# A change to a kernel

A Trainium2 kernel in raw Bass. Each change is traced through the code before it is run; then its result is given, and at the end why.

## The inputs

From the reference program:

~~~python
D_MODEL = 1024
BATCH = 1
SEQ = 256
DEPTH = 2
DEC_BATCH = 8
DEC_SEQ = 4
PAST_LEN = 1024
PAGE_SIZE = 128
HEAD_DIM = 64
N_HEADS_A = D_MODEL // (2 * HEAD_DIM)
N_HEADS_B = D_MODEL // (2 * HEAD_DIM)
W_A = N_HEADS_A * HEAD_DIM
W_B = N_HEADS_B * HEAD_DIM
MIX_WIDTH = W_A + W_B
SPLITS = (W_A, 2 * W_A, 3 * W_A, 3 * W_A + W_B, 3 * W_A + 2 * W_B)
DILATED_BRANCHES = ((128, 1), (512, 4), (2048, 16))
MAX_WINDOW = 2048
Q_BLOCK = 128
D_FF = 2816
N_EXPERTS = 8
TOP_K = 2
D_FF_EXPERT = 3584
N_DENSE = (DEPTH + 1) // 2
N_MOE = DEPTH // 2
DEEPNORM_ALPHA = (2 * DEPTH) ** 0.25
DEEPNORM_BETA = (8 * DEPTH) ** -0.25
SB_BIAS_INIT = -7.0
LN_EPS = 1e-5
RMS_EPS = 1e-6
kernel_name = 'hybrid_dilated_stickbreaking_decode_step'
~~~

The reference program's inputs, by name, type and shape:

~~~text
x_prompt: float32 [1, 256, 1024]
x_sample: float32 [8, 4, 1024]
cache_sb_k: float32 [2, 80, 128, 8, 64]
cache_sb_v: float32 [2, 80, 128, 8, 64]
cache_swa_k: float32 [2, 8, 1024, 8, 64]
cache_swa_v: float32 [2, 8, 1024, 8, 64]
page_table: int32 [8, 8]
w_in: float32 [2, 1024, 3072]
sb_bias: float32 [2, 8]
g_mix_a: float32 [2, 512]
g_mix_b: float32 [2, 512]
w_o: float32 [2, 1024, 1024]
ln_mix_g: float32 [2, 1024]
ln_mix_b: float32 [2, 1024]
ln_ffn_g: float32 [2, 1024]
ln_ffn_b: float32 [2, 1024]
w_gate: float32 [1, 1024, 2816]
w_up: float32 [1, 1024, 2816]
w_down: float32 [1, 2816, 1024]
w_router: float32 [1, 1024, 8]
we_gate: float32 [1, 8, 1024, 3584]
we_up: float32 [1, 8, 1024, 3584]
we_down: float32 [1, 8, 3584, 1024]
~~~

## The kernel

This version passes the check below. Parts that the changes do not touch are left out, as marked.

~~~python
from contextlib import ExitStack
import numpy as np
import concourse.bass as bass
from concourse import mybir
F32 = mybir.dt.float32
I32 = mybir.dt.int32
ALU = mybir.AluOpType
ACT = mybir.ActivationFunctionType
AX = mybir.AxisListType.X
P = 128
D = 1024
KD = D // P
SEQ, NS, DEC = 256, 8, 4
LAYERS = 2
HEADS, HD = 8, 64
HP = HEADS // 2
WID = HEADS * HD
PAST, PAGE = 1024, 128
PAGES = PAST // PAGE
SAMPLE = NS * DEC
ROWS = (P, P, SAMPLE)
T = len(ROWS)
TOK = SEQ + SAMPLE
FF, FFE, EXPERTS = 2816, 3584, 8
CH = 512
FPC = CH // P
SLOT = KD * CH
NSLOT = 7
TOP_K = 2
ITEM = 128
PASSES = -(-TOK // ITEM)
ITEMS = TOP_K * TOK // ITEM + EXPERTS
SPARSE = 512
SWA_TILES = 5
SWA_KEYS = SWA_TILES * P
KTILES = PAGES + SWA_TILES
GSEQ = P // SAMPLE
GROUPS = NS // GSEQ
SCALE = HD ** -0.5
ALPHA = (2 * LAYERS) ** 0.25
LN_EPS, RMS_EPS = 1e-5, 1e-6
BIG = 1e34
NEG = -1e30
BRANCHES = ((128, 1), (512, 4), (2048, 16))
def position_tables():
    def ln_count(dist):
        n = sum((dist % d == 0) & (dist <= w) for w, d in BRANCHES)
        return np.where((dist >= 0) & (n > 0), np.log(np.maximum(n, 1)), NEG)
# ... lines 49 to 62 left out
    def by_group(a):
        a = a.transpose(2, 0, 1, 3, 4).reshape(GROUPS, P, SAMPLE)
        return a.transpose(1, 0, 2)
    tok = np.arange(P)[:, None, None] + P * np.arange(T)[None, :, None]
    one = np.ones((1, 1, EXPERTS))
    tabs = {
        "distance": dist, "ln_branches": ln_count(dist), "strict_mask": np.where(dist > 0, 0.0, NEG),
        "past_bias": np.tile(past.reshape(HEADS * DEC, SWA_KEYS), (P // (HEADS * DEC), 1)),
# ... lines 71 to 73 left out
        == np.arange(SAMPLE)[None, None, :],
# ... lines 75 to 82 left out
class Steps:
    def __init__(self, eng, sem):
        self.eng, self.sem, self.n, self.base = eng, sem, 0, None
    def value(self):
        return self.n if self.base is None else self.base + self.n
    def go(self, ins):
        self.n += 1
        ins.then_inc(self.sem, 1)
    def did(self, ins):
        self.go(ins)
        self.eng.wait_ge(self.sem, self.value())
PROJ_SLOTS = ((2, 3, 4, 5, 6, 0), (6, 1, 0, 2, 3, 4))
WO_SLOTS = ((1, 0), (1, 0))
CYCLE = ((2, 3, 4, 5, 6, 1, 0), (2, 3, 4, 5, 6, 1, 0))
DENSE_CHUNKS = [(c, min(FPC, FF // P - FPC * c)) for c in range(-(-FF // CH))]
DENSE_F = FF // P
DOWN_WHOLE = len(DENSE_CHUNKS) - 2
MOE_CHUNKS = FFE // CH
MOE_F = FFE // P
UNITS_Q, UNITS_KV = FPC, T
PROJ_UNITS = 2 * UNITS_Q + 4 * UNITS_KV
def attention_order():
    heads = {s: [2 * s, 2 * s + 1] for s in range(GSEQ)}
    heads.update({5: [8, 9, 10], 6: [11, 12, 13], 7: [14, 15]})
    steps = []
    woven = {(5, 4): [("turn", 0), ("value", 0)], (6, 0): [("value", 1)], (6, 8): [("value", 2)],
             (7, 6): [("value", 3)], (7, 9): [("select", 0)]}
    for s in range(NS):
        mine = heads.get(s, [])
        gap = {2: 6, 3: 4}.get(len(mine))
        for j in range(KTILES):
            if mine and j % gap == 0 and 0 < j // gap <= len(mine):
                steps.append(("probs", mine[j // gap - 1]))
            steps += woven.get((s, j), [])
            steps.append(("key", s, j))
            if mine and j % gap == 0 and j // gap < len(mine):
                steps.append(("score", mine[j // gap]))
        if s % GSEQ == GSEQ - 1:
            steps.append(("weigh", s // GSEQ))
    steps += [("turn", 1)] + [("value", s) for s in range(4, NS)] + [("select", 1)]
    return steps
ORDER = attention_order()
HEAD_ORDER = [(1, h) for h in range(HEADS)] + [(0, h) for h in range(HEADS)]
UNITS_OF = {"key": 1, "probs": 1, "turn": 4}
UNIT_AT, ATT_UNITS = {}, 0
for _step in ORDER:
    UNIT_AT[_step] = ATT_UNITS
    ATT_UNITS += UNITS_OF.get(_step[0], 0)
VALUES_AT = [0] * GSEQ + [1, 0] * (GSEQ // 2)
LAST_THERE = [max((x for x in range(s) if VALUES_AT[x] == VALUES_AT[s]), default=None) for s in range(NS)]
HALF = PAGES // 2
OUT_UNITS = 2 * (NS + GROUPS)
def out_unit(L, s):
    return OUT_UNITS * L + 2 * (s + s // GSEQ)
ITEM_LOADS = 3 * MOE_CHUNKS
def hybrid_decode_step(nc, ins, outs):
    y_p, y_s, sbk_p, sbv_p, sbk_s, sbv_s, swk_p, swv_p, swk_s, swv_s = outs
    ctx = ExitStack()
    with ctx:
        def sb(name, shape, dt=F32):
            return ctx.enter_context(nc.sbuf_tensor(name, shape, dt))
        def sem(name):
            return ctx.enter_context(nc.semaphore(name))
        ring = sb("ring", [P, NSLOT * SLOT])
        xT = sb("xT", [P, KD * TOK])
# ... lines 148 to 156 left out
        sb_probT = sb("sb_probT", [P, PAGES + 1, P])
        swa_probT = sb("swa_probT", [P, SWA_TILES + 1, P])
        own_head = sb("own_head", [P, HEADS])
        token_of = sb("token_of", [P, GROUPS, SAMPLE])
# ... lines 161 to 165 left out
        dstat = sb("dstat", [P, 4])
        pages = sb("pages", [1, NS * PAGES], I32)
        plan = sb("plan", [1, ITEMS + 2], I32)
        psum = ctx.enter_context(nc.psum_tensor("psum", [P, 8 * CH], F32))
        def bank(b, n=1):
            return psum[:, b * CH:(b + n) * CH]
        xTv = xT[:, :].rearrange("p (k t) -> p k t", k=KD)
        kv = kv_or_h[:, 0:T * 4 * WID].rearrange("p (t g f) -> p t g f", t=T, g=4)
# ... lines 174 to 178 left out
        probs = xT[:, 0:PAST + SAMPLE]
        keeps = xT[:, PAST + SAMPLE:2 * (PAST + SAMPLE) + 1]
        own_o = keeps[:, 0:2 * WID].rearrange("p (m d) -> p m d", m=2)
        att, att_at = ring[:, 2 * SLOT:7 * SLOT], [0]
        def take_att(*shape):
            n = int(np.prod(shape))
            v = att[:, att_at[0]:att_at[0] + n]
            att_at[0] += n
            assert att_at[0] <= 5 * SLOT
            return v.rearrange("p (a b) -> p a b", b=shape[-1]) if len(shape) > 1 else v
        k_half = [take_att(PAGES // 2, WID) for _ in range(3)]
        k_swa = take_att(SWA_TILES, WID)
        v_sb = [take_att(PAGES, WID), att[:, 0:PAGES * WID].rearrange("p (a b) -> p a b", b=WID)]
        v_swa = [take_att(SWA_TILES, WID), k_swa]
        kstage = take_att(4, WID)
        swa_s = take_att(SWA_KEYS + SAMPLE)
# ... lines 195 to 207 left out
        NI = ITEMS + 1
        def rows_of(where, at, n, m):
            return where[:, at:at + n * m].rearrange("p (t e) -> p t e", t=n)
# ... lines 211 to 223 left out
        tp_full, tp_free = sem("transposes_done"), sem("transposes_copied")
# ... lines 225 to 229 left out
        vsb_in, vswa_in = ([sem(f"{name}{a}") for a in range(2)] for name in ("vsb_in", "vswa_in"))
        qblk_ready = sem("qblk_ready")
        d_scored, sb_exped, swa_taken = sem("dec_scored"), sem("sb_exponentials"), sem("swa_scores_taken")
        sb_new_masked, swa_exped = sem("sb_new_masked"), sem("swa_exponentials")
        sb_weights, swa_weights = sem("sb_weights"), sem("swa_weights")
        d_o, d_ocopied = sem("dec_o_done"), sem("dec_o_copied")
# ... lines 236 to 248 left out
        act_step, dve_step, dve_tail = sem("act_step"), sem("dve_step"), sem("dve_tail")
        KHALF_USES = [len(range(a, 2 * NS, 3)) for a in range(3)]
        DENSE_GU = 2 * DENSE_F
        tp_at = {}
        u = 0
        for L in range(LAYERS):
# ... lines 255 to 259 left out
        def slot_view(s, k=KD):
            return ring[:, s * SLOT:(s + 1) * SLOT].rearrange("p (k f) -> p k f", k=k)
        stream = []
        used = [None] * NSLOT
        def chunk(key, slot, src, shape_k, freed):
            loads[slot] += 1
            stream.append((key, slot, src, shape_k, used[slot], loads[slot]))
            used[slot] = freed
        for L in range(LAYERS):
# ... lines 269 to 293 left out
        def item_slot(n):
            return CYCLE[1][n % NSLOT]
        def item_loaded(eng, n, i):
            s = item_slot(n)
            eng.wait_ge(w_loaded[s], 16 * 3 * i + 16 * (moe_base[s] + n // NSLOT + 1))
        def arrived(eng, key):
            s, v = loaded_at[key]
            eng.wait_ge(w_loaded[s], v)
            return slot_view(s, FPC if key[1] == "d" else KD)
        def projection_used(L, slot):
            c = PROJ_SLOTS[L].index(slot)
            return proj_done, PROJ_UNITS * L + sum(UNITS_KV if x % 3 else UNITS_Q for x in range(c + 1))
        def page_numbers(eng, first_page, n):
            return [eng.value_load(pages[0:1, first_page + j:first_page + j + 1],
                                   min_val=0, max_val=ins["cache_sb_k"].shape[1] - 1) for j in range(n)]
        def load_pages(eng, L, dst, name, loaded, numbers):
            cache = ins[name][L].rearrange("b n h d -> b n (h d)")
            for j, page in enumerate(numbers):
                eng.dma_start(dst[:, j, :], cache[bass.ds(page, 1), :, :].rearrange("o p f -> (o p) f"))\
                   .then_inc(loaded, 16)
        def load_window(eng, L, dst, name, loaded, s):
            seq = ins[name][L, s].rearrange("n h d -> n (h d)")
            near = seq[SPARSE:PAST, :].rearrange("(p c) f -> p c f", c=SWA_TILES - 1)
            eng.dma_start(dst[:, 0:SWA_TILES - 1, :], near).then_inc(loaded, 16)
            far = seq[0:SPARSE, :].rearrange("(a b) f -> a b f", b=16)
            for b in range(DEC):
                eng.dma_start(dst[32 * b:32 * b + 32, SWA_TILES - 1, :], far[:, b, :]).then_inc(loaded, 16)
        block = ctx.enter_context(nc.Block())
        @block.sync
        def _(sp):
            def tab(dst, name):
                sp.dma_start(dst, ins[name]).then_inc(tables_in, 16)
# ... lines 326 to 329 left out
            def load(n):
                key, slot, src, k, freed, _ = stream[n]
                if freed:
                    sp.wait_ge(*freed)
                w = src.shape[-1] if k == KD else None
                dst = slot_view(slot, k)
                dst = dst[:, :, 0:w] if k == KD else dst[:, 0:src.shape[1], :]
                sp.dma_start(dst, src).then_inc(w_loaded[slot], 16)
            names = {key: n for n, (key, *_) in enumerate(stream)}
            for n in range(6):
# ... lines 340 to 350 left out
            for L in range(LAYERS):
                if L == 1:
                    for c in range(6):
                        load(names[L, "proj", c])
                for c in range(2):
                    load(names[L, "wo", c])
                def unit_done(step):
                    return tp_at[L, "att"] + UNIT_AT[step] + 1
                def load_half(n, numbers):
                    if n >= 3:
                        sp.wait_ge(tp_full, unit_done(("key", (n - 3) // 2, 4 * ((n - 3) % 2) + 3)))
                    load_pages(sp, L, k_half[n % 3], "cache_sb_k", khalf_in[n % 3], numbers)
                sp.wait_ge(tables_in, 16 * 11)
                numbers = page_numbers(sp, 0, HALF)
                for s in range(NS):
# ... lines 366 to 371 left out
                    if s:
                        sp.wait_ge(tp_full, unit_done(("key", s - 1, KTILES - 1)))
                    else:
                        sp.wait_ge(*projection_used(L, 3))
                        sp.wait_ge(*projection_used(L, 4))
                    load_window(sp, L, k_swa, "cache_swa_k", kswa_in, s)
                for s in range(NS):
                    if VALUES_AT[s] == 1:
                        last = LAST_THERE[s]
                        sp.wait_ge(*((d_o, out_unit(L, last) + 1) if last is not None
                                     else (tp_full, unit_done(("key", NS - 1, PAGES - 1)))))
                        load_pages(sp, L, v_sb[1], "cache_sb_v", vsb_in[1], numbers)
                        later = [x for x in range(s + 1, NS) if VALUES_AT[x] == 1]
                        if later:
                            numbers = page_numbers(sp, PAGES * later[0], PAGES)
                        sp.wait_ge(*((d_o, out_unit(L, last) + 2) if last is not None
                                     else (tp_full, unit_done(("key", NS - 1, KTILES - 1)))))
                        load_window(sp, L, v_swa[1], "cache_swa_v", vswa_in[1], s)
                sp.wait_ge(d_o, OUT_UNITS * (L + 1))
                sp.wait_ge(tp_full, tp_at[L, "merge"])
                for a, name in enumerate(("ln_mix_g", "ln_mix_b")):
                    sp.dma_start(ln_gb[:, a, :], ins[name][L].partition_broadcast(P)).then_inc(ln_in, 16)
# ... lines 394 to 424 left out
            def item_expert(i):
                return sp.value_load(plan[0:1, bass.ds(i + 1, 1)], min_val=0, max_val=EXPERTS - 1)
# ... lines 427 to 444 left out
        def _(pool):
            copies = [(src[L].rearrange("b n h d -> b (n h d)"), dst[L].rearrange("b n h d -> b (n h d)"), b)
                      for L in range(LAYERS)
                      for src, dst in ((ins["cache_swa_k"], swk_s), (ins["cache_swa_v"], swv_s)) for b in range(NS)]
            def shift(done, value):
                src, dst, b = copies.pop(0)
                n = (PAST - DEC) * WID
                pool.wait_ge(done, value)
                pool.dma_start(dst[b, 0:n].rearrange("(a c) -> a c", a=240),
                               src[b, DEC * WID:PAST * WID].rearrange("(a c) -> a c", a=240)).then_inc(shifted, 16)
            for L in range(LAYERS):
                for n in range(6):
                    shift(proj_done, PROJ_UNITS * L + 7 + 2 * n)
                pool.wait_ge(proj_free, PROJ_UNITS * (L + 1))
                if L == 0:
                    pool.wait_ge(tables_in, 16 * 11)
                for g, (prompt, sample) in enumerate(((swk_p, None), (swv_p, None), (sbk_p, sbk_s), (sbv_p, sbv_s))):
                    for t in range(2):
# ... lines 463 to 468 left out
                numbers = page_numbers(pool, 0, PAGES)
                for s in here:
                    if s:
                        pool.wait_ge(d_o, out_unit(L, LAST_THERE[s]) + 1)
                    load_pages(pool, L, v_sb[0], "cache_sb_v", vsb_in[0], numbers)
                    if s != here[-1]:
                        numbers = page_numbers(pool, PAGES * here[here.index(s) + 1], PAGES)
                    if s:
                        pool.wait_ge(d_o, out_unit(L, LAST_THERE[s]) + 2)
                    load_window(pool, L, v_swa[0], "cache_swa_v", vswa_in[0], s)
                    if s == 0:
                        for g, dst in enumerate((swk_s, swv_s)):
                            for b in range(NS):
                                pool.dma_start(dst[L, b, PAST - DEC:PAST].rearrange("t h d -> t (h d)"),
                                               kv[DEC * b:DEC * b + DEC, 2, g, :]).then_inc(stored_win, 16)
                if L == 0:
                    for n in range(11):
# ... lines 486 to 488 left out
            while copies:
                shift(e_gu, 4 * len(copies))
            pool.wait_ge(stored_kv, 16 * LAYERS * 10)
            pool.wait_ge(stored_win, 16 * LAYERS * 2 * NS)
            pool.wait_ge(shifted, 16 * LAYERS * 2 * NS)
        @block.tensor
        def _(pe):
            def transpose_unit(u, parts, dst):
                if u >= 2:
                    pe.wait_ge(tp_free, u - 1)
                for o, src in zip(dst(bank(u % 2)), parts):
                    last = pe.transpose(o, src, ident[0:src.shape[0], 0:src.shape[0]])
                last.then_inc(tp_full, 1)
            def token_to_feature(u, src):
                for t, ready in enumerate(src):
                    ready(t)
                    r = ROWS[t]
                    for g in range(2):
                        transpose_unit(u + 2 * t + g, [src_tok[0:r, t, (4 * g + j) * P:(4 * g + j + 1) * P] for j in range(4)],
                                       lambda b: [b[:, j * r:(j + 1) * r] for j in range(4)])
# ... lines 509 to 512 left out
            for L in range(LAYERS):
# ... lines 514 to 540 left out
                def bank6_free(scores, outputs):
                    if n0 + scores:
                        pe.wait_ge(masked, n0 + scores)
                    if n0 + outputs:
                        pe.wait_ge(o_copied, n0 + outputs)
                def head_scores(n):
                    m, h = HEAD_ORDER[n]
                    rows = slice(HD * (h % 2), HD * (h % 2) + HD)
                    k = HP * m + h // 2
                    bank6_free(n, n)
                    b = bank(6)
                    pe.matmul(b[:, 0:P], qT[rows, k, 0:P], kT[rows, k, 0:P], start=True, stop=True)
                    pe.matmul(b[:, P:3 * P], qT[rows, k, P:SEQ], kT[rows, k, 0:SEQ], start=True, stop=True)\
                        .then_inc(scored, 1)
# ... lines 555 to 567 left out
                def keys_scored(s, j):
                    pe.wait_ge(tp_free, units + UNIT_AT["key", s, j] + 1)
                    m = 1 if j < PAGES else 0
                    at = 2 * CH + j * P if j < PAGES else 4 * CH + (j - PAGES) * P
                    rows = slice(SAMPLE * (s % GSEQ), SAMPLE * (s % GSEQ) + SAMPLE)
                    stage = kstage[:, (KTILES * s + j) % 4, :]
                    for a in range(HP):
                        last = pe.matmul(psum[rows, at:at + P], qblk[s % 2][:, m, a * SAMPLE:(a + 1) * SAMPLE],
                                         stage[:, a * P:(a + 1) * P], start=a == 0, stop=a == HP - 1)
                    last.then_inc(d_scored, 1)
                def new_keys_scored(s):
                    rows = slice(SAMPLE * (s % GSEQ), SAMPLE * (s % GSEQ) + SAMPLE)
                    for m in (1, 0):
                        at = 5 * CH + P + SAMPLE * m
                        for a in range(HP):
                            last = pe.matmul(psum[rows, at:at + SAMPLE], qblk[s % 2][:, m, a * SAMPLE:(a + 1) * SAMPLE],
                                             kT[:, HP * m + a, SEQ:TOK], start=a == 0, stop=a == HP - 1)
                    last.then_inc(d_scored, 1)
                def key_tile(s, j):
                    g = s // GSEQ
                    if j == 0:
                        pe.wait_ge(qblk_ready, B + s + 1)
                    if j in (0, PAGES // 2):
                        n = 2 * s + j // 4
                        pe.wait_ge(khalf_in[n % 3], 64 * (KHALF_USES[n % 3] * L + n // 3 + 1))
                    if j == PAGES:
                        pe.wait_ge(kswa_in, 16 * 5 * (B + s + 1))
                    src = k_half[(2 * s + j // 4) % 3][:, j % 4, :] if j < PAGES else k_swa[:, j - PAGES, :]
                    transpose_unit(units + UNIT_AT["key", s, j], [src[:, a * P:(a + 1) * P] for a in range(HP)],
                                   lambda b: [b[:, a * P:(a + 1) * P] for a in range(HP)])
                    if j == 1 and s % GSEQ == 0 and (g or L):
                        pe.wait_ge(sb_exped, 2 * (GROUPS * L + g))
                    if j == PAGES + 1 and s % GSEQ == 0 and (g or L):
                        pe.wait_ge(swa_taken, GROUPS * L + g)
                    if j:
                        keys_scored(s, j - 1)
                    if j == KTILES - 1:
                        keys_scored(s, j)
                        new_keys_scored(s)
                def turn(g):
                    u = units + UNIT_AT["turn", g]
                    pe.wait_ge(sb_weights, GROUPS * L + g + 1)
                    for a in range(2):
                        transpose_unit(u + a, [probs[:, (4 * a + j) * P:(4 * a + j + 1) * P] for j in range(4)],
                                       lambda b: [b[:, j * P:(j + 1) * P] for j in range(4)])
                    pe.wait_ge(swa_weights, GROUPS * L + g + 1)
                    transpose_unit(u + 2, [swa_s[:, j * P:(j + 1) * P] for j in range(4)],
                                   lambda b: [b[:, j * P:(j + 1) * P] for j in range(4)])
                    transpose_unit(u + 3, [swa_s[:, 4 * P:5 * P], swa_s[:, SWA_KEYS:SWA_KEYS + SAMPLE],
                                           probs[:, PAST:PAST + SAMPLE]],
                                   lambda b: [b[:, 0:P], b[0:SAMPLE, P:2 * P], b[0:SAMPLE, 2 * P:3 * P]])
                def out_quadrant(n):
                    if n >= 4:
                        pe.wait_ge(d_ocopied, n - 3)
                    return bank(7)[SAMPLE * (n % 4):SAMPLE * (n % 4) + SAMPLE, :]
                def value(s):
                    if s % GSEQ == 0:
                        pe.wait_ge(tp_free, units + UNIT_AT["turn", s // GSEQ] + 4)
                    cols = slice(SAMPLE * (s % GSEQ), SAMPLE * (s % GSEQ) + SAMPLE)
                    where = VALUES_AT[s]
                    n = out_unit(L, s)
                    uses = VALUES_AT.count(where) * L + VALUES_AT[:s + 1].count(where)
                    for m, count, v, pT, vnew, loaded in (
                            (1, PAGES, v_sb[where], sb_probT, kv[0:SAMPLE, 2, 3, :], (vsb_in[where], 16 * PAGES * uses)),
                            (0, SWA_TILES, v_swa[where], swa_probT, kv[0:SAMPLE, 2, 1, :], (vswa_in[where], 16 * 5 * uses))):
                        pe.wait_ge(*loaded)
                        o = out_quadrant(n)
                        n += 1
                        for j in range(count):
                            pe.matmul(o, pT[:, j, cols], v[:, j, :], start=j == 0, stop=False)
                        last = pe.matmul(o, pT[0:SAMPLE, count, cols], vnew, start=False, stop=True)
                        last.then_inc(d_o, 1)
                def select(g):
                    n = out_unit(L, GSEQ * (g + 1)) - 2
                    pe.wait_ge(d_ocopied, n)
                    for a, m in enumerate((1, 0)):
                        pe.matmul(out_quadrant(n + a), token_of[:, g, :], own_o[:, m, :], start=True, stop=True)\
                          .then_inc(d_o, 1)
                for step in ORDER:
                    if step[0] == "score":
# ... lines 648 to 650 left out
                    elif step[0] == "key":
                        key_tile(step[1], step[2])
                    elif step[0] == "turn":
                        turn(step[1])
                    elif step[0] == "value":
                        value(step[1])
                    elif step[0] == "select":
                        select(step[1])
                pe.wait_ge(d_ocopied, OUT_UNITS * (L + 1))
                src_tok = o_or_acc
                token_to_feature(tp_at[L, "merge"], [lambda t: pe.wait_ge(rms_scaled, T * L + t + 1)] * T)
                pe.wait_ge(tp_free, tp_at[L, "mix"])
                w_o = [arrived(pe, (L, "wo", c)) for c in range(2)]
                for t in range(T):
# ... lines 665 to 670 left out
                src_tok = x_tok
                token_to_feature(tp_at[L, "mix"], [lambda t: pe.wait_ge(ln_done, 2 * T * L + t + 1)] * T)
                pe.wait_ge(tp_free, tp_at[L, "mix"] + 6)
                pe.wait_ge(wo_added, 6 * (L + 1))
                if L == 0:
# ... lines 676 to 687 left out
                    def down(f, w, t):
                        for h in range(2):
                            last = pe.matmul(bank(2 + 2 * t + h)[0:ROWS[t], :], hT[:, f, t * P:t * P + ROWS[t]],
                                             w[:, f % FPC, h * CH:(h + 1) * CH], start=f == 0, stop=f == DENSE_F - 1)
                        return last
# ... lines 693 to 720 left out
            def gather(value):
                pe.wait_ge(pick_ready, value)
                for g in range(2):
                    for j in range(4):
                        k = 4 * g + j
                        for t in range(T):
                            last = pe.matmul(bank(g)[:, j * ITEM:(j + 1) * ITEM],
                                             x_tok[0:ROWS[t], t, k * P:(k + 1) * P], pick[0:ROWS[t], t, :],
                                             start=t == 0, stop=t == T - 1)
                    last.then_inc(gathered, 1)
# ... lines 731 to 780 left out
        def _(act):
            st = Steps(act, act_step)
            def copy_unit(u, dst, src, scale=None):
                act.wait_ge(tp_full, u + 1)
                act.copy(dst, src(bank(u % 2))).then_inc(tp_free, 1)
# ... lines 786 to 800 left out
            for L in range(LAYERS):
# ... lines 802 to 809 left out
                def head_exponentials(n):
                    m, h = HEAD_ORDER[n]
                    act.wait_ge(masked, n0 + n + 1)
                    if m == 0:
                        for q, cols in enumerate((slice(0, P), slice(P, 3 * P))):
                            last = act.activation(head_e[:, cols], head_e[:, cols], ACT.Exp, bias=stat[:, q:q + 1],
                                                  accum_out=stat[:, 2 + q:3 + q])
                    else:
                        last = act.activation(head_e, head_e, ACT.Exp, bias=sb_bias[:, L, h:h + 1])
                    last.then_inc(expd, 1)
                def weigh(g):
                    act.wait_ge(d_scored, (KTILES + 1) * (B + GSEQ * (g + 1)))
                    act.activation(probs[:, 0:PAST], bank(2, 2), ACT.Exp, bias=sb_bias_rows[:, L:L + 1], scale=SCALE)\
                        .then_inc(sb_exped, 1)
                    act.wait_ge(sb_new_masked, GROUPS * L + g + 1)
                    act.activation(probs[:, PAST:PAST + SAMPLE], probs[:, PAST:PAST + SAMPLE], ACT.Exp,
                                   bias=sb_bias_rows[:, L:L + 1]).then_inc(sb_exped, 1)
                    act.wait_ge(swa_taken, GROUPS * L + g + 1)
                    act.activation(swa_s, swa_s, ACT.Exp, bias=dstat[:, 0:1], accum_out=dstat[:, 1:2]).then_inc(swa_exped, 1)
                for step in ORDER:
                    u = units + UNIT_AT[step]
# ... lines 831 to 842 left out
                    elif step[0] == "weigh":
                        weigh(step[1])
                    elif step[0] == "turn":
                        if step[1] or L:
                            act.wait_ge(d_o, out_unit(L, GSEQ * step[1]))
                        for a, dst in enumerate((sb_probT[:, 0:4, :], sb_probT[:, 4:8, :], swa_probT[:, 0:4, :])):
                            copy_unit(u + a, dst, lambda b: b.rearrange("p (j q) -> p j q", j=4))
                        act.wait_ge(tp_full, u + 4)
                        b = bank((u + 3) % 2)
                        act.copy(swa_probT[:, 4, :], b[:, 0:P])
                        act.copy(swa_probT[0:SAMPLE, 5, :], b[0:SAMPLE, P:2 * P])
                        act.copy(sb_probT[0:SAMPLE, 8, :], b[0:SAMPLE, 2 * P:3 * P]).then_inc(tp_free, 1)
                for t in range(T):
                    r = ROWS[t]
                    if t == 0:
                        act.wait_ge(o_copied, n0 + 2 * HEADS)
                    if t == 2:
                        act.wait_ge(d_ocopied, OUT_UNITS * (L + 1))
                    for m in range(2):
                        st.did(act.activation(mean_sq_out[0:r, :], o_or_acc[0:r, t, m * WID:(m + 1) * WID], ACT.Square,
# ... lines 863 to 866 left out
                def ln_roots(base):
                    for t in range(T):
                        act.wait_ge(var_ready, base + t + 1)
                        act.activation(norm[0:ROWS[t], t, 23:24], norm[0:ROWS[t], t, 22:23], ACT.Sqrt).then_inc(ln_root, 1)
# ... lines 871 to 883 left out
            def copy_gathered(i):
                for g in range(2):
                    act.wait_ge(gathered, 2 * i + (g + 1))
                    act.copy(xg[:, 4 * g:4 * g + 4, :], bank(g).rearrange("p (k s) -> p k s", k=4)).then_inc(gather_copied, 1)
# ... lines 888 to 906 left out
        def _(v):
# ... lines 908 to 921 left out
            for L in range(LAYERS):
# ... lines 923 to 939 left out
                def queries(s):
                    if s >= 2:
                        v.wait_ge(d_scored, (KTILES + 1) * (B + s - 1))
                    for m in range(2):
                        for u in range(2):
                            rows = slice(HD * u, HD * u + HD)
                            dst = qblk[s % 2][rows, m, 4 * u:4 * u + 124].rearrange("p (a x) -> p a x", x=4)[:, ::10, :]
                            last = v.tensor_copy(dst, qT[rows, HP * m:HP * m + HP, SEQ + DEC * s:SEQ + DEC * (s + 1)])
                            if (m, u) == (1, 1):
                                last.then_inc(qblk_ready, 1)
                            else:
                                st.go(last)
# ... lines 952 to 994 left out
                def take(n):
                    m, h = HEAD_ORDER[n]
                    v.wait_ge(pv_done, n0 + n + 1)
                    b = bank(6)[:, 384:512]
                    o = o_or_acc[:, 0:2, m * WID + h * HD:m * WID + (h + 1) * HD]
                    if m == 0:
                        st.go(v.tensor_scalar(o[:, 0, :], b[:, 0:HD], stat[:, 4:5], None, ALU.mult))
                        v.tensor_scalar(o[:, 1, :], b[:, HD:2 * HD], stat[:, 5:6], None, ALU.mult).then_inc(o_copied, 1)
                    else:
                        v.tensor_copy(o, b.rearrange("p (t d) -> p t d", t=2)).then_inc(o_copied, 1)
                    v.wait_ge(o_copied, n0 + n + 1)
                def weigh(g):
                    v.wait_ge(d_scored, (KTILES + 1) * (B + GSEQ * (g + 1)))
                    v.scalar_tensor_tensor(probs[:, PAST:PAST + SAMPLE], bank(5)[:, P + SAMPLE:P + 2 * SAMPLE], SCALE,
                                           new_bias[:, 1, g, :], ALU.mult, ALU.add).then_inc(sb_new_masked, 1)
                    st.go(v.scalar_tensor_tensor(swa_s[:, 0:SWA_KEYS], psum[:, 4 * CH:4 * CH + SWA_KEYS], SCALE,
                                                 past_bias[:, :], ALU.mult, ALU.add))
                    st.did(v.scalar_tensor_tensor(swa_s[:, SWA_KEYS:], bank(5)[:, P:P + SAMPLE], SCALE,
                                                  new_bias[:, 0, g, :], ALU.mult, ALU.add))
                    v.reduce_max(dstat[:, 0:1], swa_s, AX, negate=True).then_inc(swa_taken, 1)
                    v.wait_ge(sb_exped, 2 * (W + g + 1))
                    e, keep = probs, keeps[:, 0:PAST + SAMPLE]
                    st.go(v.memset(keeps[:, PAST + SAMPLE:], 1.0))
                    st.did(v.tensor_scalar(keep, e, BIG, 1.0, ALU.min, ALU.add))
                    st.did(v.reciprocal(keep, keep))
                    st.did(v.scalar_tensor_tensor(e, e, BIG, keep, ALU.min, ALU.mult))
                    st.did(v.tensor_tensor_scan(keep[:, ::-1], keep[:, ::-1], keep[:, ::-1], 1.0, ALU.mult, ALU.min))
                    v.tensor_tensor(e, e, keeps[:, 1:], ALU.mult).then_inc(sb_weights, 1)
                    v.wait_ge(swa_exped, W + g + 1)
                    st.did(v.reciprocal(dstat[:, 2:3], dstat[:, 1:2]))
                    v.tensor_scalar(swa_s, swa_s, dstat[:, 2:3], None, ALU.mult).then_inc(swa_weights, 1)
                def take_values(s):
                    rows = slice(SAMPLE * (s % GSEQ), SAMPLE * (s % GSEQ) + SAMPLE)
                    for a, m in enumerate((1, 0)):
                        n = out_unit(L, s) + a
                        v.wait_ge(d_o, n + 1)
                        o = bank(7)[SAMPLE * (n % 4):SAMPLE * (n % 4) + SAMPLE, :]
                        v.tensor_tensor(own_o[rows, m, :].rearrange("p (h d) -> p h d", h=HEADS),
                                        o.rearrange("p (h d) -> p h d", h=HEADS),
                                        own_head[rows, :, None].to_broadcast([SAMPLE, HEADS, HD]), ALU.mult)\
                         .then_inc(d_ocopied, 1)
                def select(g):
                    for a, m in enumerate((1, 0)):
                        n = out_unit(L, GSEQ * (g + 1)) - 2 + a
                        v.wait_ge(d_o, n + 1)
                        o = bank(7)[SAMPLE * (n % 4):SAMPLE * (n % 4) + SAMPLE, :]
                        dst = o_or_acc[0:SAMPLE, 2, m * WID:(m + 1) * WID]
                        if g == 0:
                            v.tensor_copy(dst, o).then_inc(d_ocopied, 1)
                        else:
                            v.tensor_tensor(dst, dst, o, ALU.add).then_inc(d_ocopied, 1)
                queries(0)
                for step in ORDER:
# ... lines 1048 to 1054 left out
                    elif step[0] == "weigh":
                        weigh(step[1])
                    elif step[0] == "value":
                        take_values(step[1])
                    elif step[0] == "select":
                        select(step[1])
                for t in range(T):
                    r = ROWS[t]
                    n = norm[0:r, t, :]
                    v.wait_ge(act_step, 2 * T * L + 2 * (t + 1))
                    v.tensor_scalar(n[:, 2:4], n[:, 0:2], 1.0 / WID, RMS_EPS, ALU.mult, ALU.add).then_inc(sq_done, 1)
                    v.wait_ge(rms_root, T * L + t + 1)
                    st.did(v.reciprocal(n[:, 18:20], n[:, 4:6]))
# ... lines 1068 to 1074 left out
                for t in range(T):
                    for c in range(2):
                        r = ROWS[t]
                        v.wait_ge(wo_done, 2 * T * L + 2 * t + c + 1)
                        x = x_tok[0:r, t, c * CH:(c + 1) * CH]
                        v.scalar_tensor_tensor(x, x, ALPHA, bank(2 + 2 * t + c)[0:r, :], ALU.mult, ALU.add).then_inc(wo_added, 1)
                    v.wait_ge(wo_added, 2 * T * L + 2 * t + 2)
                    layer_norm(t, 2 * T * L, 64 * L + 32, st)
# ... lines 1083 to 1109 left out
            def make_pick(rank, steps):
                for t in range(T):
                    last = v.tensor_scalar(pick[0:ROWS[t], t, :], slot_number[0:ROWS[t], :], rank(t), None, ALU.is_equal)
                    if t < T - 1:
                        steps.go(last)
                last.then_inc(pick_ready, 1)
# ... lines 1116 to 1151 left out
            def every_item(x):
                return x.unsqueeze(1).to_broadcast([P, NI, EXPERTS])
# ... lines 1154 to 1169 left out
            K = 2 + 3 * MOE_CHUNKS
# ... lines 1171 to 1201 left out
_OUTS = [(1, 256, 1024), (8, 4, 1024),
         (2, 1, 256, 8, 64), (2, 1, 256, 8, 64), (2, 8, 4, 8, 64), (2, 8, 4, 8, 64),
         (2, 1, 256, 8, 64), (2, 1, 256, 8, 64), (2, 8, 1024, 8, 64), (2, 8, 1024, 8, 64)]
def kernel(**inputs):
# ... lines 1206 to 1215 left out
    inputs["sb_bias_rows"] = _np.tile(_np.repeat(inputs["sb_bias"], 4, axis=1), 4).T
    for name, a in list(inputs.items()) + list(position_tables().items()):
        a = _np.ascontiguousarray(a)
        arrays[f"in_{name}"] = a
        ins[name] = nc.dram_tensor(f"in_{name}", a.shape, _mybir.dt.from_np(a.dtype), kind="ExternalInput").ap()
    outs = [nc.dram_tensor(f"out_{i}", shape, _mybir.dt.float32, kind="ExternalOutput").ap()
# ... lines 1222 to 1226 left out
~~~

## The check

Each version is built for the chip and then run in the instruction-level simulator with its race detector on. The run must end, and the outputs must be finite and agree with the reference within bounds. A version can fail by a data race, a semaphore race, a deadlock, NaN or inf, wrong values, a read of memory that it has not written, or a refusal by the build. The simulator fills memory that was never written with NaN and refuses most reads of bytes that still belong to an earlier tile.

## Change 1, to the kernel above

~~~diff
--- before.py
+++ after.py
@@ -105,8 +105,9 @@
     heads = {s: [2 * s, 2 * s + 1] for s in range(GSEQ)}
     heads.update({5: [8, 9, 10], 6: [11, 12, 13], 7: [14, 15]})
     steps = []
-    woven = {(5, 4): [("turn", 0), ("value", 0)], (6, 0): [("value", 1)], (6, 8): [("value", 2)],
-             (7, 6): [("value", 3)], (7, 9): [("select", 0)]}
+    woven = {at: [("value", s, 0), ("value", s, 1)] for s, at in enumerate(((5, 4), (6, 0), (6, 8), (7, 6)))}
+    woven[5, 4] = [("turn", 0, 0), ("turn", 0, 1)] + woven[5, 4]
+    woven[7, 9] = [("select", 0)]
     for s in range(NS):
         mine = heads.get(s, [])
         gap = {2: 6, 3: 4}.get(len(mine))
@@ -119,21 +120,25 @@
                 steps.append(("score", mine[j // gap]))
         if s % GSEQ == GSEQ - 1:
             steps.append(("weigh", s // GSEQ))
-    steps += [("turn", 1)] + [("value", s) for s in range(4, NS)] + [("select", 1)]
+    steps += [("turn", 1, 0), ("value", 4, 0), ("value", 5, 0), ("turn", 1, 1), ("value", 4, 1), ("value", 5, 1)]
+    steps += [("value", s, m) for s in range(6, NS) for m in range(2)] + [("select", 1)]
     return steps
 ORDER = attention_order()
 HEAD_ORDER = [(1, h) for h in range(HEADS)] + [(0, h) for h in range(HEADS)]
-UNITS_OF = {"key": 1, "probs": 1, "turn": 4}
+UNITS_OF = {"key": 1, "probs": 1}
 UNIT_AT, ATT_UNITS = {}, 0
 for _step in ORDER:
     UNIT_AT[_step] = ATT_UNITS
-    ATT_UNITS += UNITS_OF.get(_step[0], 0)
+    ATT_UNITS += 2 + _step[2] if _step[0] == "turn" else UNITS_OF.get(_step[0], 0)
 VALUES_AT = [0] * GSEQ + [1, 0] * (GSEQ // 2)
 LAST_THERE = [max((x for x in range(s) if VALUES_AT[x] == VALUES_AT[s]), default=None) for s in range(NS)]
 HALF = PAGES // 2
-OUT_UNITS = 2 * (NS + GROUPS)
-def out_unit(L, s):
-    return OUT_UNITS * L + 2 * (s + s // GSEQ)
+OUT_AT, OUT_UNITS = {}, 0
+for _step in ORDER:
+    OUT_AT[_step] = OUT_UNITS
+    OUT_UNITS += {"value": 1, "select": 2}.get(_step[0], 0)
+def out_unit(L, *step):
+    return OUT_UNITS * L + OUT_AT[step]
 ITEM_LOADS = 3 * MOE_CHUNKS
 def hybrid_decode_step(nc, ins, outs):
     y_p, y_s, sbk_p, sbv_p, sbk_s, sbv_s, swk_p, swv_p, swk_s, swv_s = outs
@@ -352,8 +357,6 @@
                 if L == 1:
                     for c in range(6):
                         load(names[L, "proj", c])
-                for c in range(2):
-                    load(names[L, "wo", c])
                 def unit_done(step):
                     return tp_at[L, "att"] + UNIT_AT[step] + 1
                 def load_half(n, numbers):
@@ -375,16 +378,19 @@
                         sp.wait_ge(*projection_used(L, 3))
                         sp.wait_ge(*projection_used(L, 4))
                     load_window(sp, L, k_swa, "cache_swa_k", kswa_in, s)
+                    if s == 0:
+                        for c in range(2):
+                            load(names[L, "wo", c])
                 for s in range(NS):
                     if VALUES_AT[s] == 1:
                         last = LAST_THERE[s]
-                        sp.wait_ge(*((d_o, out_unit(L, last) + 1) if last is not None
+                        sp.wait_ge(*((d_o, out_unit(L, "value", last, 1) + 1) if last is not None
                                      else (tp_full, unit_done(("key", NS - 1, PAGES - 1)))))
                         load_pages(sp, L, v_sb[1], "cache_sb_v", vsb_in[1], numbers)
                         later = [x for x in range(s + 1, NS) if VALUES_AT[x] == 1]
                         if later:
                             numbers = page_numbers(sp, PAGES * later[0], PAGES)
-                        sp.wait_ge(*((d_o, out_unit(L, last) + 2) if last is not None
+                        sp.wait_ge(*((d_o, out_unit(L, "value", last, 0) + 1) if last is not None
                                      else (tp_full, unit_done(("key", NS - 1, KTILES - 1)))))
                         load_window(sp, L, v_swa[1], "cache_swa_v", vswa_in[1], s)
                 sp.wait_ge(d_o, OUT_UNITS * (L + 1))
@@ -469,12 +475,12 @@
                 numbers = page_numbers(pool, 0, PAGES)
                 for s in here:
                     if s:
-                        pool.wait_ge(d_o, out_unit(L, LAST_THERE[s]) + 1)
+                        pool.wait_ge(d_o, out_unit(L, "value", LAST_THERE[s], 1) + 1)
                     load_pages(pool, L, v_sb[0], "cache_sb_v", vsb_in[0], numbers)
                     if s != here[-1]:
                         numbers = page_numbers(pool, PAGES * here[here.index(s) + 1], PAGES)
                     if s:
-                        pool.wait_ge(d_o, out_unit(L, LAST_THERE[s]) + 2)
+                        pool.wait_ge(d_o, out_unit(L, "value", LAST_THERE[s], 0) + 1)
                     load_window(pool, L, v_swa[0], "cache_swa_v", vswa_in[0], s)
                     if s == 0:
                         for g, dst in enumerate((swk_s, swv_s)):
@@ -604,44 +610,43 @@
                     if j == KTILES - 1:
                         keys_scored(s, j)
                         new_keys_scored(s)
-                def turn(g):
-                    u = units + UNIT_AT["turn", g]
-                    pe.wait_ge(sb_weights, GROUPS * L + g + 1)
-                    for a in range(2):
-                        transpose_unit(u + a, [probs[:, (4 * a + j) * P:(4 * a + j + 1) * P] for j in range(4)],
+                def turn(g, m):
+                    u = units + UNIT_AT["turn", g, m]
+                    pe.wait_ge(sb_weights if m else swa_weights, GROUPS * L + g + 1)
+                    src, new = (probs, PAST) if m else (swa_s, SWA_KEYS)
+                    for a in range(2 if m else 1):
+                        transpose_unit(u + a, [src[:, (4 * a + j) * P:(4 * a + j + 1) * P] for j in range(4)],
                                        lambda b: [b[:, j * P:(j + 1) * P] for j in range(4)])
-                    pe.wait_ge(swa_weights, GROUPS * L + g + 1)
-                    transpose_unit(u + 2, [swa_s[:, j * P:(j + 1) * P] for j in range(4)],
-                                   lambda b: [b[:, j * P:(j + 1) * P] for j in range(4)])
-                    transpose_unit(u + 3, [swa_s[:, 4 * P:5 * P], swa_s[:, SWA_KEYS:SWA_KEYS + SAMPLE],
-                                           probs[:, PAST:PAST + SAMPLE]],
-                                   lambda b: [b[:, 0:P], b[0:SAMPLE, P:2 * P], b[0:SAMPLE, 2 * P:3 * P]])
+                    if m:
+                        transpose_unit(u + 2, [probs[:, new:new + SAMPLE]], lambda b: [b[0:SAMPLE, 0:P]])
+                    else:
+                        transpose_unit(u + 1, [swa_s[:, 4 * P:5 * P], swa_s[:, new:new + SAMPLE]],
+                                       lambda b: [b[:, 0:P], b[0:SAMPLE, P:2 * P]])
                 def out_quadrant(n):
                     if n >= 4:
                         pe.wait_ge(d_ocopied, n - 3)
                     return bank(7)[SAMPLE * (n % 4):SAMPLE * (n % 4) + SAMPLE, :]
-                def value(s):
+                def value(s, m):
                     if s % GSEQ == 0:
-                        pe.wait_ge(tp_free, units + UNIT_AT["turn", s // GSEQ] + 4)
+                        pe.wait_ge(tp_free, units + UNIT_AT["turn", s // GSEQ, m] + 2 + m)
                     cols = slice(SAMPLE * (s % GSEQ), SAMPLE * (s % GSEQ) + SAMPLE)
                     where = VALUES_AT[s]
-                    n = out_unit(L, s)
                     uses = VALUES_AT.count(where) * L + VALUES_AT[:s + 1].count(where)
-                    for m, count, v, pT, vnew, loaded in (
-                            (1, PAGES, v_sb[where], sb_probT, kv[0:SAMPLE, 2, 3, :], (vsb_in[where], 16 * PAGES * uses)),
-                            (0, SWA_TILES, v_swa[where], swa_probT, kv[0:SAMPLE, 2, 1, :], (vswa_in[where], 16 * 5 * uses))):
-                        pe.wait_ge(*loaded)
-                        o = out_quadrant(n)
-                        n += 1
-                        for j in range(count):
-                            pe.matmul(o, pT[:, j, cols], v[:, j, :], start=j == 0, stop=False)
-                        last = pe.matmul(o, pT[0:SAMPLE, count, cols], vnew, start=False, stop=True)
-                        last.then_inc(d_o, 1)
+                    if m:
+                        count, v, pT, vnew = PAGES, v_sb[where], sb_probT, kv[0:SAMPLE, 2, 3, :]
+                        pe.wait_ge(vsb_in[where], 16 * PAGES * uses)
+                    else:
+                        count, v, pT, vnew = SWA_TILES, v_swa[where], swa_probT, kv[0:SAMPLE, 2, 1, :]
+                        pe.wait_ge(vswa_in[where], 16 * 5 * uses)
+                    o = out_quadrant(out_unit(L, "value", s, m))
+                    for j in range(count):
+                        pe.matmul(o, pT[:, j, cols], v[:, j, :], start=j == 0, stop=False)
+                    pe.matmul(o, pT[0:SAMPLE, count, cols], vnew, start=False, stop=True).then_inc(d_o, 1)
                 def select(g):
-                    n = out_unit(L, GSEQ * (g + 1)) - 2
+                    n = out_unit(L, "select", g)
                     pe.wait_ge(d_ocopied, n)
-                    for a, m in enumerate((1, 0)):
-                        pe.matmul(out_quadrant(n + a), token_of[:, g, :], own_o[:, m, :], start=True, stop=True)\
+                    for m in range(2):
+                        pe.matmul(out_quadrant(n + m), token_of[:, g, :], own_o[:, m, :], start=True, stop=True)\
                           .then_inc(d_o, 1)
                 for step in ORDER:
                     if step[0] == "score":
@@ -651,9 +656,9 @@
                     elif step[0] == "key":
                         key_tile(step[1], step[2])
                     elif step[0] == "turn":
-                        turn(step[1])
+                        turn(step[1], step[2])
                     elif step[0] == "value":
-                        value(step[1])
+                        value(step[1], step[2])
                     elif step[0] == "select":
                         select(step[1])
                 pe.wait_ge(d_ocopied, OUT_UNITS * (L + 1))
@@ -843,15 +848,19 @@
                     elif step[0] == "weigh":
                         weigh(step[1])
                     elif step[0] == "turn":
-                        if step[1] or L:
-                            act.wait_ge(d_o, out_unit(L, GSEQ * step[1]))
-                        for a, dst in enumerate((sb_probT[:, 0:4, :], sb_probT[:, 4:8, :], swa_probT[:, 0:4, :])):
-                            copy_unit(u + a, dst, lambda b: b.rearrange("p (j q) -> p j q", j=4))
-                        act.wait_ge(tp_full, u + 4)
-                        b = bank((u + 3) % 2)
-                        act.copy(swa_probT[:, 4, :], b[:, 0:P])
-                        act.copy(swa_probT[0:SAMPLE, 5, :], b[0:SAMPLE, P:2 * P])
-                        act.copy(sb_probT[0:SAMPLE, 8, :], b[0:SAMPLE, 2 * P:3 * P]).then_inc(tp_free, 1)
+                        g, m = step[1:]
+                        if g or L:
+                            act.wait_ge(d_o, out_unit(L, *step))
+                        if m:
+                            for a in range(2):
+                                copy_unit(u + a, sb_probT[:, 4 * a:4 * a + 4, :], lambda b: b.rearrange("p (j q) -> p j q", j=4))
+                            copy_unit(u + 2, sb_probT[0:SAMPLE, 8, :], lambda b: b[0:SAMPLE, 0:P])
+                        else:
+                            copy_unit(u, swa_probT[:, 0:4, :], lambda b: b.rearrange("p (j q) -> p j q", j=4))
+                            act.wait_ge(tp_full, u + 2)
+                            b = bank((u + 1) % 2)
+                            act.copy(swa_probT[:, 4, :], b[:, 0:P])
+                            act.copy(swa_probT[0:SAMPLE, 5, :], b[0:SAMPLE, P:2 * P]).then_inc(tp_free, 1)
                 for t in range(T):
                     r = ROWS[t]
                     if t == 0:
@@ -1015,29 +1024,27 @@
                     v.wait_ge(sb_exped, 2 * (W + g + 1))
                     e, keep = probs, keeps[:, 0:PAST + SAMPLE]
                     st.go(v.memset(keeps[:, PAST + SAMPLE:], 1.0))
-                    st.did(v.tensor_scalar(keep, e, BIG, 1.0, ALU.min, ALU.add))
+                    st.go(v.tensor_scalar(keep, e, BIG, 1.0, ALU.min, ALU.add))
+                    v.wait_ge(swa_exped, W + g + 1)
+                    st.did(v.reciprocal(dstat[:, 2:3], dstat[:, 1:2]))
+                    v.tensor_scalar(swa_s, swa_s, dstat[:, 2:3], None, ALU.mult).then_inc(swa_weights, 1)
                     st.did(v.reciprocal(keep, keep))
                     st.did(v.scalar_tensor_tensor(e, e, BIG, keep, ALU.min, ALU.mult))
                     st.did(v.tensor_tensor_scan(keep[:, ::-1], keep[:, ::-1], keep[:, ::-1], 1.0, ALU.mult, ALU.min))
                     v.tensor_tensor(e, e, keeps[:, 1:], ALU.mult).then_inc(sb_weights, 1)
-                    v.wait_ge(swa_exped, W + g + 1)
-                    st.did(v.reciprocal(dstat[:, 2:3], dstat[:, 1:2]))
-                    v.tensor_scalar(swa_s, swa_s, dstat[:, 2:3], None, ALU.mult).then_inc(swa_weights, 1)
-                def take_values(s):
+                def quadrant(n):
+                    v.wait_ge(d_o, n + 1)
+                    return bank(7)[SAMPLE * (n % 4):SAMPLE * (n % 4) + SAMPLE, :]
+                def take_values(s, m):
                     rows = slice(SAMPLE * (s % GSEQ), SAMPLE * (s % GSEQ) + SAMPLE)
-                    for a, m in enumerate((1, 0)):
-                        n = out_unit(L, s) + a
-                        v.wait_ge(d_o, n + 1)
-                        o = bank(7)[SAMPLE * (n % 4):SAMPLE * (n % 4) + SAMPLE, :]
-                        v.tensor_tensor(own_o[rows, m, :].rearrange("p (h d) -> p h d", h=HEADS),
-                                        o.rearrange("p (h d) -> p h d", h=HEADS),
-                                        own_head[rows, :, None].to_broadcast([SAMPLE, HEADS, HD]), ALU.mult)\
-                         .then_inc(d_ocopied, 1)
+                    o = quadrant(out_unit(L, "value", s, m))
+                    v.tensor_tensor(own_o[rows, m, :].rearrange("p (h d) -> p h d", h=HEADS),
+                                    o.rearrange("p (h d) -> p h d", h=HEADS),
+                                    own_head[rows, :, None].to_broadcast([SAMPLE, HEADS, HD]), ALU.mult)\
+                     .then_inc(d_ocopied, 1)
                 def select(g):
-                    for a, m in enumerate((1, 0)):
-                        n = out_unit(L, GSEQ * (g + 1)) - 2 + a
-                        v.wait_ge(d_o, n + 1)
-                        o = bank(7)[SAMPLE * (n % 4):SAMPLE * (n % 4) + SAMPLE, :]
+                    for m in range(2):
+                        o = quadrant(out_unit(L, "select", g) + m)
                         dst = o_or_acc[0:SAMPLE, 2, m * WID:(m + 1) * WID]
                         if g == 0:
                             v.tensor_copy(dst, o).then_inc(d_ocopied, 1)
@@ -1055,7 +1062,7 @@
                     elif step[0] == "weigh":
                         weigh(step[1])
                     elif step[0] == "value":
-                        take_values(step[1])
+                        take_values(step[1], step[2])
                     elif step[0] == "select":
                         select(step[1])
                 for t in range(T):
~~~

### Trace

1. Hunks in order.
   - `woven` and the tail of `steps`: "turn" and "value" gain a mixer index m (1 = `probs`/`v_sb`, 0 = `swa_s`/`v_swa`).
   - `UNITS_OF`, `UNIT_AT`: a turn counts 2+m transpose units in banks 0/1 (`tp_full`, `tp_free`).
   - `OUT_AT`, `out_unit`: bank 7 output numbers come from ORDER (`d_o`, `d_ocopied`).
   - SP: the two `wo` loads (slots 1, 0) move behind the first `load_window`. SP and Pool use new `d_o` thresholds for `v_sb`, `v_swa`.
   - PE: `turn(g, m)`, `value(s, m)`, `select` with m ascending.
   - ACT: copies into `sb_probT`/`swa_probT` split by m.
   - DVE: the `swa_s` normalisation moves ahead of the reciprocal and scan on `keeps`; `take_values(s, m)` and `quadrant`.

2. ORDER and unit counts. `2 + _step[2] if _step[0] == "turn" else ...` groups the sum inside the conditional, so m=0 adds 2 and m=1 adds 3. One group takes 5 units instead of 4, 10 over both groups instead of 8. Can a producer and a consumer disagree? PE m=0 issues one unit in `range(2 if m else 1)` and then `u + 1`; ACT copies u and waits `u + 2`, incrementing once. PE m=1 issues u, u+1, u+2; ACT runs `copy_unit` three times. `value` waits `UNIT_AT[...] + 2 + m`, the end of that turn. Counts match, and bank parity comes from `u % 2` on both sides.

3. Output numbers. Group 0: value(0,0)=0, (0,1)=1, through (3,1)=7, select 0 = 8 and 9. Group 1: (4,0)=10, (5,0)=11, (4,1)=12, (5,1)=13, (6,0)=14, (6,1)=15, (7,0)=16, (7,1)=17, select 1 = 18, 19. Total 20, equal to the old 2*(8+2). Quadrant n%4 for n=12 is 0, last used by n=8; `out_quadrant` waits `d_ocopied` >= 9, which is copy of unit 8. DVE walks the same ORDER with `v.wait_ge(d_o, n + 1)`. Layer 1 begins at 20, a multiple of 4, so the quadrants line up.

4. Select. PE now writes n+0 with `own_o[:, 0, :]` and DVE adds n+0 into `m * WID` with m=0. The old order was m=1 first on both; both sides turned over together. PE waits `d_ocopied` >= n, that is 8 or 18, so all eight values of the group are in `own_o`.

5. ACT guards. Turn(1,0) waits `d_o` >= 10 and turn(1,1) waits >= 12. `swa_probT` was last read by value(3,0)=6, `sb_probT` by value(3,1)=7. Does ACT at turn(1,1) wait on something behind it? Units 10 and 11 need `tp_free` of turn(1,0), copied earlier by ACT, and the `v_swa` loads; neither needs turn(1,1). In layer 1, turn(0,0) waits 20 and turn(0,1) waits 20, all of layer 0. No cycle.

6. Loads of values. `VALUES_AT` is [0,0,0,0,1,0,1,0]. SP for s=6 has last=4: `v_sb[1]` waits `d_o` >= 13 (value(4,1) done), then `v_swa[1]` waits >= 11. Pool for s=5 has last=3: waits 8 then 7; for s=7, last=5: waits 14 then 12. Each threshold names the unit that read the buffer. value(6,*) comes behind (4,1) and (5,1) in PE order, so SP's wait of 13 can be met without it. `uses` for s=4 is 1, s=6 is 2, s=5 is 5, s=7 is 6; the page thresholds 16*8*uses agree with the loads.

7. The `wo` move. Does a weight land too early or does another load lose a guard? `load` keeps its own `sp.wait_ge(*freed)`, and no other printed load on slots 0 or 1 lies in the crossed stretch, so `loads[slot]` order per semaphore holds. In layer 0 slot 0 is the last projection chunk, so the old position held SP until the projections were used. The key window keeps `projection_used(L, 3)` and `(L, 4)`: its columns 6144 to 8703 of `att` are slots 3 and 4. The first `load_half` calls stand in the left-out lines 366 to 371, and `k_half[0]` and `[1]` lie in slot 2. Their guard cannot be read here. In layer 1, `PROJ_SLOTS` is (6,1,0,2,3,4): slot 2 is used after slots 1 and 0, so the old `wo` waits never covered slot 2. A separate guard had to be there already for layer 1, and the helper takes L. No printed line shows a fault.

8. DVE reorder. `st.go(v.tensor_scalar(keep, ...))` no longer waits for itself. The next `st.did(v.reciprocal(dstat[:, 2:3], ...))` waits for the full count `st.n`, the go steps included, before `reciprocal(keep, keep)`. RAW on `keep` is covered, and so is `dstat[:, 2:3]` before its use as a scalar. Step count: before 1 go + 5 did, after 2 go + 4 did; both 6, so an absolute `dve_step` value elsewhere stays valid.

9. Deadlock through `swa_exped`? ACT's weigh emits both `sb_exped` increments and then waits `swa_taken`, which DVE raises with `reduce_max` before any of the moved waits. `sb_new_masked` is also raised first. DVE's wait for `swa_exped` can be met.

10. PE may now read early. Turn(1,0) reads only `swa_s` after `swa_weights`; the part that reads `probs[:, PAST:...]` moved to m=1 behind `sb_weights`. The unit-3 mixture of both sources is gone, with `sb_probT[0:SAMPLE, 8, :]` now filled from unit u+2, `b[0:SAMPLE, 0:P]`. The transpose of [128,32] gives [32,128]; shape, identity and PSUM output are legal.

11. `own_o` aliases `keeps[:, 0:1024]`. In group 1, value(4,0) depends only on `swa_weights`, so `d_o` can reach 11 while DVE still works on the chain. Can `take_values(4, 0)` write `keeps[0:32, 0:512]` too soon? It is a DVE instruction issued after `v.tensor_tensor(e, e, keeps[:, 1:], ALU.mult)`. The scan, the last writer of `keep`, was waited for with `st.did`. What remains is a write after a read on one engine. The old code ordered it through `sb_weights` and PE; now only the queue does. The PSUM page states that the VectorE queue is strict FIFO. The VectorE page's warning in the Trainium skill concerns read-after-write without a semaphore, and this write reads no result of the multiply. The multiply's own output is `probs`, disjoint from `keeps`. Strict FIFO of read streams closes the hazard, though whether the detector asks for more on a same-engine overwrite is the residual doubt.

12. Correction to step 11's scope: are the later units similar? take_values(4,1) waits `d_o` >= 13, and value(4,1) stands behind turn(1,1), which waits `sb_weights`. Only units 10 and 11 rest on the queue. In group 0 both turns come before value(0,0), so `sb_weights` precedes every write. The previous `own_o` readers, PE's select 0, are done because DVE's select 0 waited `d_o` for units 8 and 9 before weigh(1).

13. Group 1 overwrites of `swa_s` and `probs`: DVE and ACT weigh(1) wait `d_scored` for sequence 7, issued by PE after turn(0,0) and turn(0,1) at (5,4). PE matmuls complete in order, so those reads are over.

14. Forecast. Counts, quadrants, thresholds and aliasing agree. The riskiest new access is the `own_o` write of unit 10 over `keeps`, closed by DVE program order behind `v.tensor_tensor(e, e, keeps[:, 1:], ALU.mult)` and the `st.did` on the scan. The unseen first `load_half` guard is second. A pass is expected; a data race would be the way it fails.

Verdict before the run: it passes the check (chance of passing: 80 in 100).

### Result

The version failed with a data race.

~~~text
RaceCondition: Single-core race (core 0)
WRITE(xT) without proper synchronization with prior op READ(xT) which is DVE instruction #248, but this WRITE is only synchronized with DVE instructions through #247.
Prior Instruction I-11363 : DVE TensorTensor wait:S[dve_step]>=154 out=[dt.float32@xT_set:[[2304, 128], [1, 1056]]] in=[dt.float32@xT_set:[[2304, 128], [1, 1056]], dt.float32@xT_set+1057:[[2304, 128], [1, 1056]]] op=AluOpType.mult  update:S[sb_weights]++1
Current Instruction I-11365 : DVE TensorTensor wait:S[dec_o_done]>=11 out=[dt.float32@xT_set+1056:[[2304, 32], [1, 512]]] in=[dt.float32@psum_set+265728:[[4096, 32], [1, 512]], dt.float32@own_head_set:[[8, 32], [1, 8], [0, 64]]] op=AluOpType.mult  update:S[dec_o_copied]++1
~~~

## Trying a fix

The pair is the one step 11 weighs and wrongly leaves to queue order. I-11363, DVE #248, is `v.tensor_tensor(e, e, keeps[:, 1:], ALU.mult)`, reading `xT` from column 1057; its own `dve_step` >= 154 covers the scan, #247. I-11365 is `take_values(4, 0)`, writing columns 1056 to 1567 of rows 0 to 31 through `own_o`. Its `dec_o_done` >= 11 is unit 10, whose PE chain holds `swa_weights`, now raised before #248. Putting `("value", 4, 0)` before `("turn", 1, 1)` removed the `sb_weights` link. A repair must make DVE wait for the multiply's completion before units 10 and 11. One wait at the end of `weigh` covers both, keeping PE's split order; later units already follow `turn(1, 1)`.

~~~diff
--- before.py
+++ after.py
@@ -1033,4 +1033,5 @@
                     st.did(v.tensor_tensor_scan(keep[:, ::-1], keep[:, ::-1], keep[:, ::-1], 1.0, ALU.mult, ALU.min))
                     v.tensor_tensor(e, e, keeps[:, 1:], ALU.mult).then_inc(sb_weights, 1)
+                    v.wait_ge(sb_weights, W + g + 1)
                 def quadrant(n):
                     v.wait_ge(d_o, n + 1)
~~~

The multiply raises `sb_weights` once per group, and `W` is already the group base in the neighbouring waits, so the new wait counts exactly it. DVE then holds `take_values(4, 0)` and `(5, 0)` until the read has ended. The producer is already issued, so no cycle and no step count changes. The remaining risk is a second fault, likeliest around the moved `wo` loads and the left-out first `load_half` guard; a pass is expected. Chance of passing: 86 in 100.

The patched version passed the check.

The pass confirms that the reported race is gone and that no second fault showed, around the moved `wo` loads either; the patched version was not run on a chip. The wait cures the fault. In group 0 it adds order that nothing needs, since both turns already precede the first value, and it holds DVE's next instruction until the multiply ends. `W` is set on a left-out line; its neighbouring uses support the reading.

## Why change 1 failed

The deciding rule comes from the message: for this checker, program order on DVE does not put an overwrite behind an earlier read. Before the change `turn(g)` waited for `sb_weights` before any value of the group, so `d_o` carried the multiply's completion back to DVE.

On a chip, the Trainium skill's VectorE model says that an instruction is held when its PSUM input starts in another quadrant than the last one. The overwrite reads PSUM from partition 64 (265728 = 64 × 4096 + 3584), and the preceding PSUM reads in `weigh` start at partition 0. It is therefore held until the multiply finishes. By that model, which no vendor document describes, only the checker objects. Not run on a chip.

The trace in hindsight. Step 11 found the exact pair and then closed it wrongly: "Strict FIFO of read streams closes the hazard". The PSUM page's strict FIFO gives queue order, not completion. A warning about read-after-write is no permission for an overwrite. Step 11 itself noted "The old code ordered it through `sb_weights` and PE; now only the queue does".

The printed code hinted at the checker's rule: even on one engine `st.did` waits between dependent DVE instructions, while this multiply had an increment that DVE no longer waited for, directly or through PE, before unit 10. Step 11 also left out the held rule, which is what supports safety on the chip.

Step 14 repeated the error with "closed by DVE program order" and counted the aliasing as agreed. The recounted output numbers, load thresholds and `dve_step` totals stand. The `wo` move doubted in step 7 is also in the patched version, which passed.

To carry over. When a change splits a wait so that one result travels ahead of another, follow each aliased buffer to its next overwrite and find the semaphore wait that covers its last reader. In this checker, same-engine DVE order does not cover a write after a read.
